# A change to a kernel

A Trainium2 kernel in raw Bass. Each change is traced through the code before it is run; then its result is given, and at the end why.

## The inputs

From the reference program:

~~~python
D_MODEL = 1024
BATCH = 1
SEQ = 1024
DEPTH = 1
HEAD_DIM = 64
DIL_GROUPS = ((128, 1), (512, 4), (2048, 16))
N_DIL_GROUPS = 3
A_HEADS_PER_GROUP = 4
A_HEADS = N_DIL_GROUPS * A_HEADS_PER_GROUP
A_WIDTH = A_HEADS * HEAD_DIM
A_OUT = A_HEADS_PER_GROUP * HEAD_DIM
SB_HEADS = 8
SB_WIDTH = SB_HEADS * HEAD_DIM
BLOCK = 128
ROPE_THETA = 10000.0
MEM_LEN = 256
X_HEADS = 4
X_HEAD_DIM = 128
X_WIDTH = X_HEADS * X_HEAD_DIM
D_FF = ((8 * D_MODEL // 3 + 127) // 128) * 128
CONV_WIDTH = 3
EPS = 1e-6
IN_COLS = 3 * A_WIDTH + 3 * SB_WIDTH + 2 * D_MODEL
CHUNK = 64
N_META = 16
Q_BLOCK = 128
NEG_INF = -1e30
ROPE_BASE = 10000.0
FOX_HEADS = 8
FOX_HEAD_DIM = D_MODEL // (2 * FOX_HEADS)
FOX_WIDTH = FOX_HEADS * FOX_HEAD_DIM
MLA_HEADS = 8
MLA_NOPE_DIM = 64
MLA_ROPE_DIM = 32
MLA_V_DIM = D_MODEL // (2 * MLA_HEADS)
MLA_Q_RANK = D_MODEL // 4
MLA_KV_RANK = D_MODEL // 8
MLA_QK_DIM = MLA_NOPE_DIM + MLA_ROPE_DIM
MLA_WIDTH = MLA_HEADS * MLA_V_DIM
D_IN = sum(IN_SPLITS)
def setup_inputs(seed=0):
    out = dict(first_inputs(seed))
    for name, value in second_inputs(seed + 1).items():
        if name != "x":
            out[name + "_2"] = value
    return out
def setup_inputs(seed=0):
    import zlib
    import numpy as np
    out = dict(_drawn_inputs(seed))
    spreads = {}
    factors = {'ln_mix_g': 3.94,
     'b_gate': 8.0,
     'ln_x_g': 8.0,
     'ln_mem_g': 8.0,
     'q_norm_2': 6.078,
     'kv_norm_2': 3.896,
     'ln_ffn_g': 5.76,
     'conv_b': 6.079}
    for name, (base, spread) in spreads.items():
        noise = np.random.default_rng([zlib.crc32(name.encode()), seed]).standard_normal(out[name].shape)
        drawn = base * np.exp(spread * noise) if base else spread * noise
        out[name] = __import__('jax').numpy.asarray(drawn.astype(out[name].dtype))
    for name, factor in factors.items():
        out[name] = (out[name] * factor).astype(out[name].dtype)
    return out
~~~

## The kernel

This version passes the check below. Parts that the changes do not touch are left out, as marked.

~~~python
from contextlib import ExitStack
import concourse.bass as bass
from concourse import mybir
F32 = mybir.dt.float32
F32R = mybir.dt.float32r
BF16 = mybir.dt.bfloat16
ACT = mybir.ActivationFunctionType
ALU = mybir.AluOpType
AX_X = mybir.AxisListType.X
P = 128
D = 1024
C = D // P
T = 1024
NT = T // P
HALF = 512
MEM = 256
META = 16
# ... lines 18 to 27 left out
NEG = -1e30
# ... lines 29 to 82 left out
def a_order():
    out, unit = [], 0
    banks = [(g, u) for g in range(A_GROUPS) for u in range(4 if g < 2 else 2)]
    for h in range(2):
        for x, (g, u) in enumerate(banks):
# ... lines 88 to 97 left out
    for h in range(2):
        for x, (g, u) in enumerate(banks):
# ... lines 100 to 106 left out
                unit += 1
            if (h, x) == (0, 6):
                out.append(("row", 1))
    out += [("pv",) + w for w in second[-2:]]
    return out
A_LAST = (3, 3, 1)
def key_cuts():
    cuts = []
    for t in range(NT):
        end = META + (t + 1) * P
        parts = -(-end // HALF)
        step = -(-end // (4 * parts)) * 4
        cuts.append([(k, min(step, end - k)) for k in range(0, end, step)])
    return cuts
KEY_CUTS = key_cuts()
TWO = ((0, 0, META + P), (1, META + P, META + 2 * P))
def pair_order(metas=True):
    out, unit = ([("k", 0), ("v", 1), ("vtm", 2)], 3) if metas else ([], 0)
    chunks = [(t, c) for t in range(2, NT) for c in range(len(KEY_CUTS[t]))]
    blocks = [(hf, j) for hf in range(2) for j in range(-1, 4 + 4 * hf)]
    first = [[("p1two", h)] + [("p1", h, t, c) for t, c in chunks] for h in range(2)]
    n = 0
    def emit(*what):
        nonlocal unit
        out.append(what + (unit,))
        unit += 1
    def second(h, x, riders):
        nonlocal n
        half, j = blocks[x]
        emit("p2", h, half, j, n)
        n += 1
        for what in riders:
            emit(*what)
        if n >= 2:
            out.append(("lo", n - 2))
        if n >= LAG + 1:
            out.append(("pv",) + (lambda m: (m // 14,) + blocks[m % 14] + (m,))(n - LAG - 1))
    for what in first[0]:
        emit(*what)
    for what in first[1][:2]:
        emit(*what)
    emit("mt", 0)
    for what in first[1][2:7]:
        emit(*what)
    rest = first[1][7:]
    for x in range(14):
        second(0, x, rest[x:x + 1])
        if x == 10:
            emit("mt", 1)
    for x in range(14):
        second(1, x, [])
    out.append(("lo", 27))
    for m in range(28 - LAG, 28):
        out.append(("pv", 1) + blocks[m % 14] + (m,))
    assert unit == (FOX_UNITS if metas else MLA_UNITS)
# ... lines 162 to 167 stand in the diff
def x_order():
    out, unit = [], 0
    for what in (("s", 0, 0), ("s", 0, 1), ("s", 0, 2), ("s", 0, 3), ("s", 1, 0), ("s", 1, 1), ("t", 0, 0),
                 ("s", 1, 2), ("t", 0, 1), ("pv", 0, 0), ("s", 1, 3), ("t", 1, 0), ("pv", 0, 1), ("t", 1, 1),
                 ("pv", 1, 0), ("pv", 1, 1)):
        out.append(what + (unit,))
        unit += {"s": 1, "t": 2, "pv": 0}[what[0]]
    assert unit == X_UNITS
    return out
X_UNITS = 16
def program(nc, a, out):
    st_load = Stage(None, 1, ["x"] * 11, 0, 0)
    st_nmem = Stage(st_load, 1, [], 0, 0)
    st_kv = Stage(st_nmem, 1, list("wwwwo"), 0, 8)
    st_nmix = Stage(st_kv, 1, [], 0, 0)
    A_JOBS = list("wwwwwwwwwx") + ["o"] * 6
    A_UNITS = 10 + 10 + 2 + 20
    st_a = [Stage(st_nmix, 1, A_JOBS, A_UNITS, 9)]
    st_a.append(Stage(st_a[0], 1, A_JOBS, A_UNITS, 9))
    st_sb = Stage(st_a[1], 2, list("wwwxo") * 2, 48, 6)
    st_g0 = Stage(st_sb, 1, list("wwxw"), 0, 3)
    st_g = Stage(st_g0, 7, list("w") + list("xxxxxxxw") + list("wxw"), 0, 4)
    st_g1 = Stage(st_g, 1, list("xxxxxxxw"), 0, 1)
    st_nx = Stage(st_g1, 1, [], 0, 0)
    X_JOBS = list("wwoo") + list("xxxw") * 2
    st_x = [Stage(st_nx, 1, X_JOBS, X_UNITS, 4)]
    st_x.append(Stage(st_x[0], 1, X_JOBS, X_UNITS, 4))
    st_nf = Stage(st_x[1], 1, [], 0, 0)
    st_f0 = Stage(st_nf, 1, list("wwww"), 0, 4)
    st_ffn = Stage(st_f0, D_FF // 256 - 1, list("w") + list("xxxw") * 2 + list("www"), 0, 6)
    st_f1 = Stage(st_ffn, 1, list("xxxw") * 2, 0, 2)
    st_nfin = Stage(st_f1, 1, [], 0, 0)
    st_nprem = Stage(st_nfin, 1, [], 0, 0)
    st_gt0 = Stage(st_nprem, 1, ["w", "w"] + ["x"] * 8, 0, 2)
    st_gt = Stage(st_gt0, 3, ["w", "w"], 0, 2)
    st_log = Stage(st_gt, 1, ["w"], 1, 1)
    st_fox = Stage(st_log, 1, list("wwwxoo") * 4, 4 * FOX_UNITS, 12)
    st_lat = Stage(st_fox, 1, list("wwww"), 1, 4)
    st_nq = Stage(st_lat, 1, [], 0, 0)
    st_nkv = Stage(st_nq, 1, [], 0, 0)
    st_nkvm = Stage(st_nkv, 1, [], 0, 0)
    st_mla = Stage(st_nkvm, 4, [], MLA_UNITS, 2)
    st_out = Stage(st_mla, 1, [], 0, 16)
    last = st_out
    NTILES = last.w0 + last.iters * last.tiles
    scratch_c = nc.dram_tensor("decay_rows", (2, 8, T + META), F32, kind="Internal").ap()
    scratch_t = nc.dram_tensor("residual_by_token", (T, D), F32, kind="Internal").ap()
    scratch_h = nc.dram_tensor("residual_spill", (P, C * T), F32, kind="Internal").ap()
    with ExitStack() as ctx:
        def sem(name):
            return ctx.enter_context(nc.semaphore(name))
        def sb(name, shape, dt=F32, where=ctx):
            return where.enter_context(nc.sbuf_tensor(name, shape, dt))
        h_at = -(-nc.sbuf_base // 32) * 32
        hT = sb("hT", [P, C, T])
        NH = sb("NH", [P, C, T + META], F32R)
        nl_at = -(-nc.sbuf_base // 32) * 32
        NL = sb("NL", [P, C, T + META], F32R)
# ... lines 226 to 231 left out
        identb = masks[:, 0, :]
# ... lines 233 to 237 left out
        m_mla, m_mlaT = masks[:, 8, :], masks[:, 9, :]
# ... lines 239 to 358 left out
        PL = [over_h(f"probs_low{n}", [P, HALF]) for n in range(4)]
# ... lines 360 to 365 left out
        rot_parts, rot_q = (nc.alloc_sbuf_tensor_at(n, [P, T], F32, offset=over[0] + k * T * 4)
                            for k, n in enumerate(("rotation_parts", "rotated_queries")))
        chunk = lambda t_, c, n: t_[:, c:c + 1, 0:n].rearrange("p a b -> p (a b)")
        QH, QL = ([[chunk(t_, 4 * s_ + h, T) for h in range(2)] for s_ in range(2)] for t_ in (NH, NL))
        KH, KL = ([[chunk(t_, 4 * s_ + 2 + h, T + META) for h in range(2)] for s_ in range(2)] for t_ in (NH, NL))
# ... lines 371 to 382 left out
        w_high = sem("w_high_ready")
        w_ready = sem("w_ready")
# ... lines 385 to 424 left out
        m_job, km_hi, vm_in, m_set, m_filled, m_u, m_den, m_rec, m_mul = (
# ... lines 426 to 483 left out
        NORM = {}
# ... lines 485 to 502 left out
        def square_at(name, c):
            sq_, nrm_ = NORMS[name][6:8]
            for n, group in enumerate(SUMMED.get(name, ())):
# ... lines 506 to 550 left out
        def norm_sums(pe, name, c):
            st, src, width, _, d, dst, sq_, nrm_ = NORMS[name]
            call, base, split, squares = NORM[name]
# ... lines 554 to 570 left out
        def norm_pe(pe, name, first=0):
            st, src, width, _, d, dst, sq_, nrm_ = NORMS[name]
            call, base, split, squares = NORM[name]
# ... lines 574 to 580 left out
        def norm_rows(pe, name):
            st, src, width, _, d, dst, sq_, nrm_ = NORMS[name]
            call, base = NORM[name][0:2]
            nt, rows = max(width // P, 1), min(width, P)
            pe.wait_ge(n_rs, call + 1)
            if base:
                pe.wait_ge(n_tmp, base)
# ... lines 588 to 592 left out
        def norm_dve(dve, name):
            st, src, width, g_, d, dst, sq_, nrm_ = NORMS[name]
            call, base, split, squares = NORM[name]
# ... lines 596 to 636 left out
        def busy(o, n):
            for _ in range(n):
                nc.tensor.matmul(o, identb, masks[:, 0:4, :].rearrange("p a b -> p (a b)"), start=True, stop=True)
# ... lines 640 to 643 left out
        def dense(pe, st, i, k, w, xh, xl, kc=C, width=T, ready=None, at=0, step=P, meta=None, parts=None,
                  last_half=None, between={}):
            slot = (st.w0 + w) % 2
            pe.wait_ge(w_ready, st.tile(i, w) + 1)
            wait_pair(pe, st, i, k)
            part = lambda t, c: t[slot][:, at + c * step:at + c * step + P]
# ... lines 650 to 658 left out
            for h0 in range(0, width, HALF):
# ... lines 660 to 662 left out
                for c in range(kc):
                    if (h0, c) in between:
                        between[h0, c]()
                    if ready is not None and h0 == 0:
                        pe.wait_ge(parts or n_lo, ready + c + 1)
# ... lines 668 to 670 left out
        def dense_meta(pe, st, k, w, u):
            slot = (st.w0 + w) % 2
            pe.wait_ge(w_ready, st.tile(0, w) + 1)
            wait_bank(pe, st, 0, u)
            for x in (2, 0, 1):
# ... lines 676 to 679 left out
                for c in range(C):
                    cs = slice(c * P, (c + 1) * P)
# ... lines 682 to 696 left out
        def dense2(pe, st, i, k, w, ready, parts=None, apart=1):
            for x in range(2):
                pe.wait_ge(w_ready, st.tile(i, w + x) + 1)
# ... lines 700 to 702 left out
            for c, x in order:
                pe.wait_ge(parts or n_lo, ready + c + 1)
                if True:
                    slot, cs = (st.w0 + w + x) % 2, slice(c * P, (c + 1) * P)
# ... lines 707 to 711 left out
        def update(pe, st, i, k0, w0, xh, xl, kc, norm=None, last_half=None):
            per = C // kc
            for f in range(C):
                dense(pe, st, i, k0 + f, w0 + f // per, xh, xl, kc=kc, at=(f % per) * P, step=per * P,
# ... lines 716 to 734 left out
        def load_parts(sp, st, i, w, before, parts):
            slot = (st.w0 + w) % 2
            sp.wait_ge(w_ready, st.tile(i, w) - 1)
            sp.nop(nofuse=True)
            for dst, src in parts[:-1]:
                sp.dma_start(dst(w_raw[slot]), src).then_inc(w_part, 16)
            sp.wait_ge(w_part, (before + len(parts) - 1) * 16)
            sp.nop(nofuse=True)
            dst, src = parts[-1]
# ... lines 744 to 746 left out
        def load_tile(sp, st, i, w, *parts):
            slot = (st.w0 + w) % 2
            if not (isinstance(i, int) and st.tile(i, w) < 2):
                sp.wait_ge(w_ready, st.tile(i, w) - 1)
                sp.nop(nofuse=True)
            for first, n, src in parts:
                kc = src.shape[1]
                sp.dma_start(w_raw[slot][:, first:first + kc * n].rearrange("p (c n) -> p c n", c=kc),
                             src).then_inc(w_landed[slot], 16 // len(parts))
# ... lines 756 to 787 left out
        def _(sp):
# ... lines 789 to 809 left out
            for p in range(2):
                A = st_a[p]
                for g in range(A_GROUPS):
                    for n, first in enumerate((QA, KA, VA)):
# ... lines 814 to 823 left out
            with sp.Fori(0, SB.iters) as i:
                for q in range(2):
                    for n, first in enumerate((QB, KB, VB)):
# ... lines 827 to 874 left out
            def fox_tiles(pb):
                for n, first in enumerate((FQ, FK, FV)):
# ... lines 877 to 919 left out
            for pm in range(4):
# ... lines 921 to 925 left out
                for h in range(2):
                    wait_unit_freed(sp, MLA, pm, m_turn[h])
                    for x, part in enumerate((mtH, mtL)):
                        sp.dma_start(QL[pm % 2][h][ROWS + x:ROWS + x + 1, :].bitcast(F32).rearrange("o (a b) -> o a b", b=P),
# ... lines 930 to 932 left out
                if n == 3:
                    sp.wait_ge(p_o, 9)
                    sp.dma_start(g_post[:, :], a["norm_post_2"].broadcast_to([P, D])).then_inc(g_rows, 16)
            for t in range(NT):
                sp.wait_ge(out_ready, t + 1)
                sp.dma_start(out[t * P:(t + 1) * P, :], yF[:, t, :]).then_inc(out_stored[t % 2], 16)
            for n in range(2):
                sp.wait_ge(out_stored[n], 16 * NT // 2)
        @block.gpsimd
        def _(pool):
            def split(slot, n):
                pool.nop(nofuse=True)
                nc.gpsimd.tensor_copy(WH[slot][:, :], w_raw[slot][:, :]).then_inc(w_high, 1)
                pool.wait_ge(w_high, n + 1)
                nc.gpsimd.tensor_tensor(WL[slot][:, :], w_raw[slot][:, :], WH[slot][:, :].bitcast(F32),
                                        ALU.subtract).then_inc(w_ready, 1)
            for slot in range(2):
                pool.wait_ge(w_landed[slot], 16)
                split(slot, slot)
            def tiles(first, last):
                with pool.Fori(first // 2, last // 2) as i:
                    for slot in range(2):
                        pool.wait_ge(w_landed[slot], i * 16 + 16)
                        pool.wait_ge(tile_done, i * 2 + (slot - 1))
                        split(slot, i * 2 + slot)
            ahead = SB.w0 + 2
            tiles(2, ahead)
            with pool.Fori(0, SB.iters) as i:
                for q in range(2):
                    for k in range(3):
                        n, slot = ahead + 3 * q + k, (ahead + 3 * q + k) % 2
                        pool.wait_ge(w_landed[slot], i * 48 + 16 * (n // 2 + 1))
                        pool.wait_ge(tile_done, i * 6 + (n - 1))
                        split(slot, i * 6 + n)
                    n0 = i * 48 + (24 * q + 4)
                    pool.wait_ge(s_zero, i * 2 + (q + 1))
                    for n in range(24):
                        h, half, j, chain, step_ = SBU[n]
                        c0 = sb_first(n)
                        pool.wait_ge(s_sp, n0 + (n + 1))
                        pool.wait_ge(s_tri, n0 + (n + 1))
                        pool.wait_ge(s_acc, n0 + n)
                        pool.nop(nofuse=True)
                        if j:
                            acc = accS[chain][:, c0:HALF]
                            nc.gpsimd.tensor_tensor(acc, acc, xS[n % 4][:, c0:HALF], ALU.add).then_inc(s_acc, 1)
                        else:
                            nc.gpsimd.sem_inc(s_acc, 1)
            third = MLA.w0 + 2
            def one(n):
                pool.wait_ge(w_landed[n % 2], 16 * (n // 2 + 1))
                pool.wait_ge(tile_done, n - 1)
                split(n % 2, n)
            assert third % 2 == 1
            tiles(ahead + 12, third - 1)
# ... lines 988 to 999 stand in the diff
                pool.wait_ge(m_u, 4 * pm + 3 + half)
                pool.nop(nofuse=True)
                nc.gpsimd.tensor_tensor(uF[:, hs], uF[:, hs], dF[:, hs], ALU.mult).then_inc(m_mul, 1)
                pool.wait_ge(m_mul, 2 * pm + half + 1)
                r = nc.gpsimd.tensor_tensor(oT[:, pm + 4, hs], oT[:, pm + 4, hs], uF[:, hs], ALU.mult)
                if half:
# ... lines 1006 to 1011 stand in the diff
                finish(pm, 0)
                finish(pm, 1)
            one(third + 8)
            tiles(third + 9, NTILES)
            if NTILES % 2:
                pool.wait_ge(w_landed[0], 16 * (NTILES // 2 + 1))
                pool.wait_ge(tile_done, NTILES - 2)
                split(0, NTILES - 1)
        @block.scalar
        def _(act):
            def row_squares(k):
                act.wait_ge(x_landed[k], 16)
                if k >= 2:
                    act.wait_ge(n_ss, k - 1)
                nc.scalar.activation(sq[k % 2][:, :], rows_of[k][:, :], ACT.Square, accum_out=square_sums[:, k:k + 1])\
                    .then_inc(n_ss, 1)
            def turned_in(k):
                wait_done(act, XS, 0, k)
                nc.scalar.activation(hT[:, :, (k - 2) * P:(k - 1) * P], pair[XS.slot(k)].rearrange("p (c n) -> p c n", c=C),
                                     ACT.Copy).then_inc(job_free[XS.slot(k)], 1)
            def key_parts(i):
                wait_done(act, KV, 0, i)
                nc.scalar.activation(xkT[:, i, :], pair[KV.slot(i)][:, 0:MEM], ACT.Copy).then_inc(job_free[KV.slot(i)], 1)
            row_squares(0)
            row_squares(1)
            act.wait_ge(eps_set, 1)
            std_by_token(act, "mem")
            for c in range(C):
                if c % 2 == 0:
                    turned_in(2 + c // 2)
                else:
                    row_squares(2 + c // 2)
                norm_high(act, "mem", c)
            for k in range(6, 10):
                row_squares(k)
            std_by_token(act, "mix")
            for c in range(C):
                if c < 4:
                    key_parts(c)
                if c == 6:
                    act.wait_ge(tile_done, KV.tile(0, 8))
                    nc.scalar.activation(xv[:, :, :], pair[KV.slot(4)].rearrange("p (t n) -> p t n", t=2),
                                         ACT.Copy).then_inc(job_free[KV.slot(4)], 1)
                norm_high(act, "mix", c)
            nc.scalar.preload_act_table_set("natural_log_exp_and_others")
            act.wait_ge(spilled, 16)
            for p in range(2):
                A = st_a[p]
                for g in range(A_GROUPS):
                    for x in range(2):
                        n, k = 6 * p + 2 * g + x, 3 * g + x
                        wait_done(act, A, 0, k)
                        if n:
                            act.wait_ge(a_q, n)
                        nc.scalar.activation(plain[:, :], pair[A.slot(k)], ACT.Copy).then_inc(job_free[A.slot(k)], 1)
# ... lines 1067 to 1069 left out
                        for q4 in range(4):
                            o, s_ = 32 * q4, 32 * (q4 ^ 1)
                            nc.scalar.activation(swap[o:o + 32, :], plain[s_:s_ + 32, :], ACT.Copy).then_inc(a_swap, 1)
# ... lines 1073 to 1176 left out
            for p in range(2):
# ... lines 1178 to 1202 left out
                def out_high(h, half):
                    hs = slice(half * HALF, (half + 1) * HALF)
# ... lines 1205 to 1306 left out
            for pb in range(4):
# ... lines 1308 to 1315 left out
                for h in range(2):
                    for src, part in decay_keys(FOX, J + 1, U, slice(HD * h, HD * h + HD)):
# ... lines 1318 to 1320 left out
                last, first = third_parts(FOX, J + 2, U + 1, slice(0, P))
# ... lines 1322 to 1351 left out
            def k_rope_high():
                act.wait_ge(kr_sum, 1)
                for h in range(2):
                    nc.scalar.activation(KH[0][h][HD:96, META:META + T], uF[0:32, :], ACT.Copy).then_inc(kr_hi, 1)
            def m_heads(to, src, high, rows=HD):
                for h in range(2):
                    nc.scalar.activation(to(h), src[rows * h:rows * h + rows, :], ACT.Copy).then_inc(high, 1)
            def m_high(pm, j):
                s, src = pm % 2, m_slot(pm, j)
                if j == QP:
                    act.wait_ge(q_rot, pm + 1)
                    m_heads(lambda h: QH[s][h][HD:96, :], rot_q, q_rh, 32)
                    return
                act.wait_ge(m_job, 5 * pm + j + 1)
                if j == QN:
                    m_heads(lambda h: QH[s][h][0:HD, :], src, q_nope)
                elif j == KN:
                    m_heads(lambda h: KH[s][h][0:HD, META:META + T], src, k_nope)
                elif j == KVM:
                    m_heads(lambda h: KH[s][h][0:HD, 0:META], src[:, 0:META], km_hi)
# ... lines 1372 to 1382 left out
            def m_numerators(pm, h, half):
                hs = slice(half * HALF, (half + 1) * HALF)
# ... lines 1385 to 1393 left out
            for pm in range(4):
                pb = pm + 4
                m_high(pm, VN)
                if pm == 0:
                    act.wait_ge(m_qk, 2)
                    for h in range(2):
                        for k_ in (KH, KL):
# ... lines 1401 to 1454 left out
        def _(dve):
# ... lines 1456 to 1501 left out
            def rope(A, p, k, dst, g):
# ... lines 1503 to 1508 left out
                for to, rows in dst:
                    r = nc.vector.tensor_tensor(to[rows, :].rearrange("p (r a) -> p r a", r=dil),
# ... lines 1511 to 1552 left out
            def gather(A, k, h, g):
# ... lines 1554 to 1556 left out
                for dst, s_ in ((acc_u[u0:u0 + HD, :], u0), (acc_d[u0:u0 + HD, :], d0)):
                    src = x[s_:s_ + HD, :]
# ... lines 1559 to 1565 left out
            q_dst = lambda g: [(qA[g][h], slice(HD * h, HD * h + HD)) for h in range(2)]
            k_dst = lambda g: [(kA[g], slice(0, P))]
# ... lines 1568 to 1610 left out
            with dve.Fori(0, SB.iters) as i:
                for q in range(2):
# ... lines 1613 to 1615 left out
                    for h in range(2):
                        rows = slice(HD * h, HD * h + HD)
# ... lines 1618 to 1669 left out
            for p in range(2):
# ... lines 1671 to 1693 left out
                def out_low(h, half):
                    hs, m = slice(half * HALF, (half + 1) * HALF), 4 * p + 2 * h + half
# ... lines 1696 to 1791 left out
            for h in range(2):
                nc.vector.memset(m3[h][:, :, :], NEG)
# ... lines 1794 to 1813 left out
            def attend_dve(st, i, q, pb, out_chunk):
# ... lines 1815 to 1821 left out
                for what in PO:
# ... lines 1823 to 1844 left out
                    elif what[0] in ("p1", "p1two"):
# ... lines 1846 to 1848 left out
                        if what[0] == "p1two":
                            for t, at, n in TWO:
                                r = nc.vector.tensor_reduce(m3[h][:, t, 0:1], bank[b][:, at:at + n], AX_X, ALU.max)
                        else:
                            t, c = what[2], what[3]
                            n = KEY_CUTS[t][c][1]
# ... lines 1855 to 1880 left out
            for pb in range(4):
# ... lines 1882 to 1885 left out
                for h in range(2):
                    dve.wait_ge(f_kh, pb * 6 + (3 * h + 3))
                    for n, (src, part) in enumerate(decay_keys(FOX, J + 1, U, slice(HD * h, HD * h + HD))):
# ... lines 1889 to 1902 left out
            def k_rope(src, done, lo, n, parts, free):
                done()
                nc.vector.tensor_tensor(parts[0][0:32, 0:n], src[0:32, 0:n], rope_m[0:32, lo:lo + n], ALU.mult)
                nc.vector.tensor_tensor(parts[1][0:32, 0:n], src[HD:96, 0:n], rope_m[HD:96, lo:lo + n], ALU.mult)\
# ... lines 1907 to 1917 left out
            def k_rope_meta():
# ... lines 1919 to 1925 left out
                for h in range(2):
                    r = nc.vector.tensor_copy(KH[0][h][HD:96, 0:META], meta_parts[0][0:32, :])
                r.then_inc(r_dve, 1)
                dve.wait_ge(r_dve, 2)
                for h in range(2):
                    quadrants_apart(nc.vector.tensor_tensor(KL[0][h][HD:96, 0:META], meta_parts[0][0:32, :],
                                                            KH[0][h][HD:96, 0:META].bitcast(F32), ALU.subtract))
            def k_rope_low(h):
                dve.wait_ge(kr_hi, h + 1)
                quadrants_apart(nc.vector.tensor_tensor(KL[0][h][HD:96, META:META + T], uF[0:32, :],
                                                        KH[0][h][HD:96, META:META + T].bitcast(F32), ALU.subtract))
# ... lines 1937 to 1946 left out
            def m_low(pm, j, h):
                s, src = pm % 2, m_slot(pm, j)[HD * h:HD * h + HD, :]
                if j == QN:
                    dve.wait_ge(q_nope, 2 * pm + h + 1)
                    r = nc.vector.tensor_tensor(QL[s][h][0:HD, :], src, QH[s][h][0:HD, :].bitcast(F32), ALU.subtract)
                elif j == QP:
                    dve.wait_ge(q_rh, 2 * pm + h + 1)
                    quadrants_apart(nc.vector.tensor_tensor(QL[s][h][HD:96, :], rot_q[32 * h:32 * h + 32, :],
                                                            QH[s][h][HD:96, :].bitcast(F32), ALU.subtract))
                    return
                elif j == KN:
                    dve.wait_ge(k_nope, 2 * pm + h + 1)
                    r = nc.vector.tensor_tensor(KL[s][h][0:HD, META:META + T], src, KH[s][h][0:HD, META:META + T].bitcast(F32), ALU.subtract)
                else:
                    dve.wait_ge(km_hi, 2 * pm + h + 1)
                    r = nc.vector.tensor_tensor(KL[s][h][0:HD, 0:META], src[:, 0:META],
                                                KH[s][h][0:HD, 0:META].bitcast(F32), ALU.subtract)
# ... lines 1964 to 1980 left out
            def m_denominators(pm, h, half):
                hs = slice(half * HALF, (half + 1) * HALF)
# ... lines 1983 to 1986 left out
            def m_invert(pm, eighth):
                qs = slice(eighth * P, (eighth + 1) * P)
                dve.wait_ge(m_den, 4 * pm + 3 + eighth // 4)
                nc.vector.reciprocal(dF[:, qs], dF[:, qs]).then_inc(m_rec, 1)
# ... lines 1991 to 2005 left out
            for pm in range(4):
                pb, seen = pm + 4, 0
                for what in PM:
# ... lines 2009 to 2031 left out
                    elif what[0] in ("p1", "p1two"):
# ... lines 2033 to 2035 left out
                        if what[0] == "p1two":
                            for t, at, n in TWO:
                                r = nc.vector.tensor_reduce(m3[h][:, t, 0:1], bank[b][:, at:at + n], AX_X, ALU.max)
                        else:
                            t, c = what[2], what[3]
                            n = KEY_CUTS[t][c][1]
# ... lines 2042 to 2064 left out
            for half in range(2):
                hs = slice(half * HALF, (half + 1) * HALF)
# ... lines 2067 to 2099 left out
        def _(pe):
# ... lines 2101 to 2119 left out
            for w in range(4):
                slot = (KV.w0 + 4 + w) % 2
                pe.wait_ge(w_ready, KV.tile(0, 4 + w) + 1)
# ... lines 2123 to 2130 left out
            for p in range(2):
# ... lines 2132 to 2137 left out
                def turn_values(g):
                    wait_freed(pe, A, 0, 3 * g + 2)
                    if g < 2:
                        if 2 * p + g:
                            pe.wait_ge(a_vfree, 2 * p + g)
                        to, done = turned_v, a_turn
                    else:
                        wait_pair(pe, A, 0, 9)
                        to, done = pair[A.slot(9)], job_done
                    for t in range(NT):
                        mm = nc.tensor.transpose(to[:, t * P:(t + 1) * P], vtmp[:, t * P:(t + 1) * P], ident)
# ... lines 2149 to 2156 left out
                for what in a_order():
                    if what[0] == "p1":
# ... lines 2159 to 2163 left out
                        for x in range(per):
                            t = per * u + x
                            q_ = qA[g][h][:, t * P:(t + 1) * P]
                            if g == 2:
                                o, ks, mk = b[:, x * P:(x + 1) * P], t * P, m_pair
                            elif t % (NT // A_DIL[g]) == 0:
                                o, ks, mk = b[:, x * 256 + P:x * 256 + 256], t * P, m_own
                            else:
                                o, ks, mk = b[:, x * 256:x * 256 + 256], (t - 1) * P, m_band
                            nc.tensor.matmul(o, q_, kA[g][:, ks:(t + 1) * P], start=True, stop=False)
                            mm = nc.tensor.matmul(o, identb, mk, start=False, stop=True)
# ... lines 2175 to 2182 left out
                    elif what[0] == "p2":
# ... lines 2184 to 2190 left out
                        for x in range(per):
# ... lines 2192 to 2203 left out
                            nc.tensor.matmul(o, identb, mk, start=False, stop=False)
# ... lines 2205 to 2207 left out
                    elif what[0] == "pv":
# ... lines 2209 to 2221 left out
                        for x in range(per):
                            t = per * u + x
                            v_ = vA[g][:, t, 0:P] if h == 0 else vA[g][:, t, HD:MW]
                            own = pA[m % 3][:, x * P:(x + 1) * P] if g == 2 else pA[m % 3][:, x * 256:x * 256 + P]
                            mm = nc.tensor.matmul(y[:, t * P:(t + 1) * P], v_, own,
# ... lines 2227 to 2232 left out
            with pe.Fori(0, SB.iters) as i:
                for q in range(2):
# ... lines 2235 to 2238 left out
                    def scores(n):
# ... lines 2240 to 2242 left out
                        ks, qs = slice(j * P, (j + 1) * P), slice(half * HALF + c0, (half + 1) * HALF)
                        o = bank[SB.bank(U + n)]
                        diag = j // 4 == half
                        nc.tensor.matmul(o[:, c0:HALF], sK[h][:, ks], sQ[h][:, qs], start=True, stop=False,
                                         skip_group_check=True)
                        mm = nc.tensor.matmul(o[:, c0:HALF], sKH[:, ks], sQL[h][:, qs], start=False, stop=not diag,
                                              skip_group_check=True)
                        if diag:
                            mm = nc.tensor.matmul(o[:, c0:c0 + P], identb, m_sb, start=False, stop=True,
# ... lines 2252 to 2301 left out
            def branches(st, i, k, w):
                dense(pe, st, i, k, w, YH[:, 0:2, :], YL[:, 0:2, :], kc=2)
                dense(pe, st, i, k + 1, w, YH[:, 2:6, :], YL[:, 2:6, :], kc=4, at=256)
# ... lines 2305 to 2318 left out
            for p in range(2):
# ... lines 2320 to 2325 left out
                for what in XO:
# ... lines 2327 to 2342 left out
                    else:
                        if x == 0:
                            wait_pair(pe, X, 0, 2 + h)
                        hs = slice(x * HALF, (x + 1) * HALF)
# ... lines 2347 to 2381 left out
            def attend_pe(st, i, q, pb, first_pass, second_pass, m_q, m_k, k_v, k_u, ready, rows_gap):
                U = FOX_UNITS * q
                def passes(o, parts, more):
                    for n, (l, r) in enumerate(parts):
                        mm = nc.tensor.matmul(o, l, r, start=(n == 0), stop=(n == len(parts) - 1 and not more))
                    return mm
                for what in PO:
# ... lines 2389 to 2392 left out
                    if what[0] == "p1two":
                        ready(h)
                        wait_bank(pe, st, i, U + unit)
                        for t, at, n in TWO:
                            passes(b[:, at:at + n], first_pass(h, slice(t * P, (t + 1) * P), slice(0, n)), True)
                            mm = nc.tensor.matmul(b[:, at + n - P:at + n], identb, m_q, start=False, stop=True)
                        mm.then_inc(unit_done, 1)
                    elif what[0] == "p1":
                        t, c = what[2], what[3]
                        k, n = KEY_CUTS[t][c]
                        wait_bank(pe, st, i, U + unit)
                        own = c == len(KEY_CUTS[t]) - 1
                        mm = passes(b[:, 0:n], first_pass(h, slice(t * P, (t + 1) * P), slice(k, k + n)), own)
                        if own:
                            mm = nc.tensor.matmul(b[:, n - P:n], identb, m_q, start=False, stop=True)
# ... lines 2408 to 2412 left out
                    elif what[0] == "p2":
# ... lines 2414 to 2418 left out
                        own = j >= 0 and j // 4 == half
                        c0 = (j % 4) * P if own else 0
                        ks, rows = (slice(0, META), META) if j < 0 else (slice(META + j * P, META + (j + 1) * P), P)
                        qs = slice(half * HALF + c0, (half + 1) * HALF)
                        mm = passes(b[0:rows, c0:HALF], second_pass(h, ks, qs), own)
                        if own:
                            mm = nc.tensor.matmul(b[:, c0:c0 + P], identb, m_k, start=False, stop=True)
                        mm.then_inc(unit_done, 1)
                    elif what[0] == "pv":
# ... lines 2428 to 2435 left out
                        vc = slice(0, P) if h == 0 else slice(HD, MW)
# ... lines 2437 to 2442 left out
            for pb in range(4):
# ... lines 2444 to 2459 left out
                attend_pe(FOX, 0, pb, pb,
                          lambda h, qs, ks: ((QS[h][:, qs], KS[h][:, ks]), (QX[h][0:ROWS, qs], KX[h][0:ROWS, ks])),
                          lambda h, ks, qs: ((KS[h][:, ks], QS[h][:, qs]), (KX[h][:, ks], QX[h][:, qs])),
# ... lines 2463 to 2471 left out
            dense(pe, LAT, 0, 1, 1, NH, NL)
            wait_bank(pe, LAT, 0, 0)
            dense(pe, LAT, 0, 2, 2, NH, NL, meta=(bank[LAT.bank(0)], 0, l_meta), between={
                (0, 4): lambda: norm_sums(pe, "q", 0), (HALF, 0): lambda: norm_sums(pe, "q", 1),
                (HALF, 6): lambda: norm_rows(pe, "q")})
            dense(pe, LAT, 0, 3, 3, NH, NL, between={
                (0, 4): lambda: norm_sums(pe, "kv", 0), (HALF, 1): rope_meta, (HALF, 3): lambda: norm_rows(pe, "kv"),
                (HALF, 6): lambda: norm_sums(pe, "kvm", 0)})
            def m_project(pm, j):
                o = m_slot(pm, j)
                before = {QN: (m_free[VN], pm), QP: (m_free[QN], pm + 1), KN: (m_free[QP], pm + 1),
                          KVM: (m_free[KN], pm + 1), VN: (m_free[KVM], pm + 1)}[j]
                if pm == 0:
                    before = {QN: (job_free[LAT.slot(2)], LAT.jobs_before(0, 2) + 1),
                              QP: (job_free[LAT.slot(3)], LAT.jobs_before(0, 3) + 1),
                              KN: (m_free[QN], 1), KVM: (m_free[QP], 1), VN: (m_free[KN], 1)}[j]
                    pe.wait_ge(n_lo, {QN: NORM["q"][2] + 2, QP: NORM["q"][2] + 2, KN: NORM["kv"][2] + 1,
                                      KVM: NORM["kvm"][2] + 1, VN: NORM["kv"][2] + 1}[j])
                pe.wait_ge(*before)
                s0, s1 = MLA.tile(pm, 0) % 2, MLA.tile(pm, 1) % 2
                if j in (QN, KN):
                    pe.wait_ge(w_ready, MLA.tile(pm, 0) + 1)
                else:
                    pe.wait_ge(w_ready, MLA.tile(pm, 1) + 1)
                late = slice(256, 256 + P)
                if j in (QN, QP, KN):
                    s, cs = (s1 if j == QP else s0), ((0,) if j == KN else (0, 1))
                    xh, xl = (kvH, kvL) if j == KN else (cqH, cqL)
                    for h0 in (0, HALF):
                        for c in cs:
                            ws = late if j == KN else slice(c * P, (c + 1) * P)
                            mm = three(o[:, h0:h0 + HALF], WH[s][:, ws], WL[s][:, ws], xh[:, c, h0:h0 + HALF],
                                       xl[:, c, h0:h0 + HALF], c == cs[0], c == cs[-1])
                elif j == KVM:
                    three(o[:, 0:META], WH[s0][:, late], WL[s0][:, late], kvH[:, 0, T:T + META], kvL[:, 0, T:T + META], True, True)\
                        .then_inc(tile_done, 1)
                    mm = three(o[0:META, HALF:HALF + P], kvH[:, 0, T:T + META], kvL[:, 0, T:T + META], WH[s1][:, late],
                               WL[s1][:, late], True, True)
                else:
                    for t in range(NT):
                        ts = slice(t * P, (t + 1) * P)
                        mm = three(o[:, ts], kvH[:, 0, ts], kvL[:, 0, ts], WH[s1][:, late], WL[s1][:, late], True, True)
                    mm.then_inc(tile_done, 1)
                    pe.wait_ge(tile_done, MLA.tile(pm, 1) + 1)
                    nc.tensor.sem_inc(m_job, 1)
                    return
                mm.then_inc(m_job, 1)
            m_project(0, QN)
            m_project(0, QP)
            norm_rows(pe, "kvm")
            m_project(0, KN)
            m_project(0, KVM)
            wait_bank(pe, MLA, 0, 0)
            busy(bank[MLA.bank(0)], 20)
            for pm in range(4):
# ... lines 2527 to 2538 stand in the diff
                            (QH[s][h][:, qs], KL[s][h][:, ks]))
                def second_pass(h, ks, qs):
                    return ((KH[s][h][:, ks], QH[s][h][:, qs]), (KH[s][h][:, ks], QL[s][h][:, qs]),
                            (KL[s][h][:, ks], QH[s][h][:, qs]))
                for what in PM:
                    if what[0] == "lo":
                        continue
                    h, unit = what[1], what[-1]
                    b = bank[MLA.bank(unit)]
                    if what[0] == "p1two":
# ... lines 2549 to 2559 stand in the diff
                        k, n = KEY_CUTS[t][c]
# ... lines 2561 to 2570 stand in the diff
                        wait_bank(pe, MLA, pm, unit)
                        nc.tensor.transpose(b[0:NT, 0:P], mN[h][:, :], ident).then_inc(unit_done, 1)
                    elif what[0] == "p2":
                        _, h, half, j, n, unit = what
                        if pm < 3 and n in M_JOB:
                            m_project(pm + 1, M_JOB[n])
                        pe.wait_ge(p_rows[h], pb * 32 + 32)
                        wait_bank(pe, MLA, pm, unit)
                        own = j >= 0 and j // 4 == half
# ... lines 2580 to 2588 stand in the diff
                        if j < 0:
                            before = 4 * pm + 2 * h + half - 1
                            if before > 0:
                                pe.wait_ge(m_u, before)
                                pe.wait_ge(m_den, before)
                            elif half == 0:
                                pe.wait_ge(m_free[KVM], 1)
                        if n == 0:
                            pe.wait_ge(m_free[VN], pm + 1)
                        pe.wait_ge(p_lo, pb * 28 + (n + 3))
                        c0 = (j % 4) * P if j >= 0 and j // 4 == half else 0
                        vc = slice(0, P) if h == 0 else slice(HD, MW)
                        rows, t = (META, NT) if j < 0 else (P, j)
                        o = pair[SU][:, half * HALF + c0:(half + 1) * HALF]
                        ph, pl = (t_[n % 4][0:rows, c0:HALF] for t_ in (PH, PL))
                        nc.tensor.matmul(o, VH[0:rows, t, vc], ph, start=(j < 0), stop=False)
                        nc.tensor.matmul(o, VH[0:rows, t, vc], pl, start=False, stop=False)
                        nc.tensor.matmul(o, VL[0:rows, t, vc], ph, start=False, stop=(j == 3 + 4 * half)).then_inc(p_pv, 1)
            pe.wait_ge(m_u, 16)
            pe.wait_ge(m_den, 16)
            pe.wait_ge(m_free[VN], 4)
            for k in range(2):
                wait_pair(pe, OUT, 0, k)
            for u in range(4):
                wait_bank(pe, OUT, 0, u)
            busy(bank[0], 6)
            for g in range(2):
                for c in range(C):
                    n = C * g + c
                    slot = (OUT.w0 + n) % 2
                    pe.wait_ge(w_ready, OUT.tile(0, n) + 1)
                    pe.wait_ge(o_low, c + 1)
                    for b in range(4):
                        if g and c == 0:
                            pe.wait_ge(y_taken[b // 2], b % 2 + 1)
                        ts = slice((4 * g + b) * P, (4 * g + b + 1) * P)
                        for h0 in (0, HALF):
                            o, hs = by_token[b][:, h0:h0 + HALF], slice(h0, h0 + HALF)
                            nc.tensor.matmul(o, NH[:, c, ts], WH[slot][:, hs], start=(c == 0), stop=False)
                            nc.tensor.matmul(o, NH[:, c, ts], WL[slot][:, hs], start=False, stop=False)
                            mm = nc.tensor.matmul(o, NL[:, c, ts], WH[slot][:, hs], start=False, stop=(c == C - 1))
                        if c == C - 1 and b < 3:
                            mm.then_inc(y_done, 1)
                    mm.then_inc(tile_done, 1)
_INS = ["x", "mem", "ln_mix_g", "w_in", "b_gate", "w_branch_a", "w_branch_b", "w_out", "ln_x_g", "ln_mem_g", "w_xq",
        "w_xkv", "w_xo", "ln_ffn_g", "w_up", "conv_w", "conv_b", "w_down", "ln_f_g", "meta_2", "norm_pre_2",
        "norm_post_2", "w_in_2", "b_f_2", "q_norm_2", "w_uq_2", "kv_norm_2", "w_ukv_2", "w_out_2"]
def vectors(inputs):
    import numpy as np
    cols = [np.asarray(inputs[n]).reshape(-1, P).T for n in (
        "ln_mix_g", "ln_x_g", "ln_mem_g", "ln_ffn_g", "ln_f_g", "norm_pre_2", "norm_post_2", "b_gate", "conv_w",
        "conv_b", "q_norm_2", "kv_norm_2")]
    b_f = np.zeros((P, 1), np.float32)
    b_f[0:8, 0] = np.asarray(inputs["b_f_2"])[0]
    return np.concatenate(cols + [b_f], axis=1)
def constants():
# ... lines 2645 to 2649 left out
    neg = lambda m: np.where(m, 0.0, NEG).astype(np.float32)
    same = row // 64 == col // 64
    masks = np.concatenate([
        np.eye(P, dtype=np.float32),
# ... lines 2654 to 2669 left out
def kernel(**inputs):
# ... lines 2671 to 2675 left out
    for name, value in [(n, inputs[n]) for n in _INS] + [("vecs", vectors(inputs))] + sorted(constants().items()):
        value = np.ascontiguousarray(value)
        arrays[f"in_{name}"] = value
        views[name] = nc.dram_tensor(f"in_{name}", value.shape, mybir.dt.from_np(value.dtype),
# ... lines 2680 to 2684 left out
~~~

## The check

Each version is built for the chip and then run in the instruction-level simulator with its race detector on. The run must end, and the outputs must be finite and agree with the reference within bounds. A version can fail by a data race, a semaphore race, a deadlock, NaN or inf, wrong values, a read of memory that it has not written, or a refusal by the build. The simulator fills memory that was never written with NaN and refuses most reads of bytes that still belong to an earlier tile.

## Change 1, to the kernel above

~~~diff
--- before.py
+++ after.py
@@ -162,6 +162,8 @@
     return out
 LAG = 3
 MLA_UNITS, FOX_UNITS = 56, 59
+CHUNK = 64
+FILLS = 7
 THIRD = 348
 QN, QP, KN, KVM, VN = range(5)
 ROWS = 126
@@ -988,12 +990,28 @@
             one(third - 1)
             pool.wait_ge(tile_done, LAT.tile(0, 4))
             pool.wait_ge(w_ready, third)
-            for s_ in range(2):
-                for h in range(2):
-                    for n, (to, value) in enumerate(((KH, 1.0), (KL, 0.0), (QH, 0.0), (QL, 0.0))):
-                        pool.wait_ge(m_filled, 8 * s_ + 4 * h + n) if s_ + h + n else None
-                        nc.gpsimd.memset(to[s_][h][96:P, :].bitcast(F32), value).then_inc(m_filled, 1)
-            pool.wait_ge(m_filled, 16)
+            def fill(s_, h):
+                steps, blocks = KH[s_][h][96:P, :], QH[s_][h][96:P, :]
+                at = FILLS * (2 * s_ + h)
+                nc.gpsimd.memset(KL[s_][h][96:P, :].bitcast(F32), 0.0).then_inc(m_filled, 1)
+                pool.wait_ge(m_filled, at + 1)
+                nc.gpsimd.memset(QL[s_][h][96:P, :].bitcast(F32), 0.0).then_inc(m_filled, 1)
+                pool.wait_ge(m_filled, at + 2)
+                nc.gpsimd.memset(steps.bitcast(F32), 1.0).then_inc(m_filled, 1)
+                pool.wait_ge(m_filled, at + 3)
+                nc.gpsimd.affine_select(steps, steps.bitcast(F32), [[1, T + META]], ALU.is_ge, 0.0,
+                                        base=-(META + CHUNK + P * (NT - 1)), channel_multiplier=P).then_inc(m_filled, 1)
+                pool.wait_ge(m_filled, at + 4)
+                nc.gpsimd.memset(blocks.bitcast(F32), NEG).then_inc(m_filled, 1)
+                pool.wait_ge(m_filled, at + 5)
+                nc.gpsimd.affine_select(blocks, blocks.bitcast(F32), [[1, T]], ALU.is_ge, 0.0,
+                                        base=-P * (NT - 1), channel_multiplier=P).then_inc(m_filled, 1)
+                pool.wait_ge(m_filled, at + 6)
+                nc.gpsimd.affine_select(blocks, blocks.bitcast(F32), [[-1, T]], ALU.is_ge, 0.0,
+                                        base=P * (NT - 1) + CHUNK - 1, channel_multiplier=-P).then_inc(m_filled, 1)
+                pool.wait_ge(m_filled, at + FILLS)
+            fill(0, 0)
+            fill(0, 1)
             def finish(pm, half):
                 hs = slice(half * HALF, (half + 1) * HALF)
                 pool.wait_ge(m_rec, 8 * pm + 4 * half + 4)
@@ -1006,6 +1024,9 @@
                     r.then_inc(p_o, 1)
             one(third)
             one(third + 1)
+            pool.wait_ge(w_ready, third + 2)
+            fill(1, 0)
+            fill(1, 1)
             for pm in range(3):
                 one(third + 2 * pm + 2)
                 one(third + 2 * pm + 3)
@@ -2527,12 +2548,12 @@
                 pb, s = pm + 4, pm % 2
                 pe.wait_ge(m_qk, 2 * pm + 1)
                 if pm < 2:
-                    pe.wait_ge(m_filled, 8 * pm + 4)
+                    pe.wait_ge(m_filled, FILLS * (2 * pm + 1))
                 if pm == 1:
                     pe.wait_ge(m_set, 4)
-                def passes(o, parts, more):
+                def passes(o, parts):
                     for n, (l, r) in enumerate(parts):
-                        mm = nc.tensor.matmul(o, l, r, start=(n == 0), stop=(n == len(parts) - 1 and not more))
+                        mm = nc.tensor.matmul(o, l, r, start=(n == 0), stop=(n == len(parts) - 1))
                     return mm
                 def first_pass(h, qs, ks):
                     return ((QH[s][h][:, qs], KH[s][h][:, ks]), (QL[s][h][0:ROWS, qs], KH[s][h][0:ROWS, ks]),
@@ -2549,11 +2570,10 @@
                         if h:
                             pe.wait_ge(m_qk, 2 * pm + 2)
                             if pm < 2:
-                                pe.wait_ge(m_filled, 8 * pm + 8)
+                                pe.wait_ge(m_filled, FILLS * (2 * pm + 2))
                         wait_bank(pe, MLA, pm, unit)
                         for t, at, n in TWO:
-                            passes(b[:, at:at + n], first_pass(h, slice(t * P, (t + 1) * P), slice(0, n)), True)
-                            mm = nc.tensor.matmul(b[:, at + n - P:at + n], identb, m_mla, start=False, stop=True)
+                            mm = passes(b[:, at:at + n], first_pass(h, slice(t * P, (t + 1) * P), slice(0, n)))
                         mm.then_inc(unit_done, 1)
                     elif what[0] == "p1":
                         t, c = what[2], what[3]
@@ -2561,10 +2581,7 @@
                         if (pm, h, t, c) == (0, 0, 3, 0):
                             m_project(0, VN)
                         wait_bank(pe, MLA, pm, unit)
-                        own = c == len(KEY_CUTS[t]) - 1
-                        mm = passes(b[:, 0:n], first_pass(h, slice(t * P, (t + 1) * P), slice(k, k + n)), own)
-                        if own:
-                            mm = nc.tensor.matmul(b[:, n - P:n], identb, m_mla, start=False, stop=True)
+                        mm = passes(b[:, 0:n], first_pass(h, slice(t * P, (t + 1) * P), slice(k, k + n)))
                         mm.then_inc(unit_done, 1)
                     elif what[0] == "mt":
                         pe.wait_ge(p_neg, pb * 2 + (h + 1))
@@ -2580,9 +2597,7 @@
                         c0 = (j % 4) * P if own else 0
                         ks, rows = (slice(0, META), META) if j < 0 else (slice(META + j * P, META + (j + 1) * P), P)
                         qs = slice(half * HALF + c0, (half + 1) * HALF)
-                        mm = passes(b[0:rows, c0:HALF], second_pass(h, ks, qs), own)
-                        if own:
-                            mm = nc.tensor.matmul(b[:, c0:c0 + P], identb, m_mlaT, start=False, stop=True)
+                        mm = passes(b[0:rows, c0:HALF], second_pass(h, ks, qs))
                         mm.then_inc(unit_done, 1)
                     else:
                         _, h, half, j, n = what
~~~

### Trace

1. The diff, in order.
- Constants: `CHUNK = 64`, `FILLS = 7`.
- Pool, first site: the sixteen one-shot memsets of rows 96 to 127 of `KH`, `KL`, `QH`, `QL` become `fill(s_, h)`. It has seven instructions on `m_filled`, three of them `affine_select`. It is called here for set 0.
- Pool, second site: `fill(1, 0)` and `fill(1, 1)` move behind `one(third + 1)` and a wait on `w_ready`.
- PE: the waits on `m_filled` become 7, 14, 21, 28. `passes` loses `more`.
- PE: the mask matmuls with `m_mla` and `m_mlaT` disappear from "p1two", "p1" and "p2", and the last product now closes the group.

2. Semaphore counts. `at = FILLS * (2 * s_ + h)` gives 0, 7, 14, 21. In `fill(0, 0)` the waits read 1, 2, 3, 4, 5, 6, 7 after each increment. In `fill(1, 1)` they read 22 to 28. PE waits `FILLS * (2 * pm + 1)`, which is 7 for pm 0 and 21 for pm 1. At the second head it waits 14 and 28. Each value means that the fill for exactly that set and head is complete. Every increment comes from Pool, one after another, each waited for, so no other increment can meet a wait.

3. Does each write follow the previous one? The Trainium skill (GPSIMD Engine Reference) warns that consecutive Pool instructions are not a barrier across cores. Here every memset is followed by a completion wait before the in-place `affine_select` on the same bytes. Rows 96 to 127 also stay with the same cores. The order is closed.

4. Does the move of set 1 close a cycle? `one(third)` waits `tile_done >= third - 1`, where `third = MLA.w0 + 2`. That means MLA tile 0 is finished, which `m_project(0, KVM)` signals before the pm loop. `one(third + 1)` waits `tile_done >= third`, which `m_project(0, VN)` supplies at (pm, h, t, c) = (0, 0, 3, 0). To arrive there PE needs `m_filled >= 7` and banks for "p1two" and the units of t = 2, all with h = 0. `fill(0, 0)` precedes both `one` calls on Pool. Head 1 needs 14, supplied by `fill(0, 1)`, also earlier. After `one(third + 1)`, `w_ready` reaches `third + 2`, so the new wait ends by Pool's own split. PE needs 21 only at pm = 1, after all of pm = 0. Pool reaches those fills without anything from pm = 1. There is no cycle.

5. Could late fills of set 1 collide with others? Set 1 is chunks 4 to 7 of `NH` and `NL`. LAT's dense reads of them end before `pool.wait_ge(tile_done, LAT.tile(0, 4))`. During pm = 0, PE's attention reads set 0. `m_heads` writes `QH[1]` rows 0:64 and 64:96; `m_low` writes rows 0:64 and 64:96 of `QL`. SP's DMA into rows `ROWS + x`, 126 and 127, of `QL[1][h]` waits for the turned unit of pm 1. PE issues that unit after waits 21 (h = 0) and 28 (h = 1), so it cannot be overwritten by the memset. The ACT copies behind `m_set` are in omitted lines (from 1401), so their rows cannot be read. The printed `m_set` wait stays, and nothing printed puts them in rows 96 and above.

6. What do the rows hold? Let p be 0 to 31 within the slice.
- `steps` keeps 1.0 where k - (16 + 64 + 896) + 128p >= 0. For p = 0, k >= 976. For p = 4, k >= 464. For p = 7, k >= 80. For p >= 8 the base is at least 48, so all stay 1.0.
- `blocks` keeps NEG where q >= 896 - 128p and q <= 959 - 128p. For p = 0 that is 896 to 959; for p = 4, 384 to 447; for p = 7, 0 to 63. For p = 8 the second test is -q - 65 >= 0, never true, so 0.0.

The product is therefore NEG exactly for a query in the first 64 of block b = 7 - p with key column at least 16 + 128b + 64.

7. Does this equal the removed mask? The reference's `CHUNK` is 64 and the mask constants (2654 to 2669) are left out. The name pair `m_mla`/`m_mlaT`, distinct from FOX's operands, fits a chunk-level mask: first half of a block barred from the second half. Under it the new form agrees. In "p1two" t = 0 covers keys 0:144, masked from 80 for queries 0 to 63; t = 1 covers 0:272, masked from 208 for queries 128 to 191. At t = 7 the last cut ends at 1040, masked from 976. Previously `b[:, n - P:n]` covered the same last 128 keys.

8. "p2": with half = 1, j = 5, `c0` is 128, keys 656:784, queries 640:1024. Block 5 first half is 640 to 703, with threshold 16 + 640 + 64 = 720, so only key rows 64 to 127 in the first 64 columns are masked. Later queries have thresholds at 848 or above, beyond these keys. For j = -1, keys 0:16 are below 80, so meta keys are never masked. For j < 4 with half = 1 nothing is masked. No stray masking.

9. Do the extra products spoil anything? NEG in `QH` also meets `KL` rows 96 and above, which are 0.0, giving a signed zero, not NaN. `QL` rows 96 to 125 are 0.0. Rows 126 and 127 of `KH` are p = 30, 31, still 1.0, so the row maximum carried in `QL` is still added once in `second_pass`, and first pass still stops `QL` at `ROWS`. `QH` is 0.0 there. Magnitude is 1e30, inside fp32; rounding of NEG is harmless since the exponential is zero anyway. One NEG per pair means no overflow.

10. Groups and persistence. `start=(n == 0)` and `stop` on the last of three parts leave each group complete, and `then_inc(unit_done, 1)` is on that last matmul. In "p1two" `mm` is the t = 1 result; matmuls complete in order by the Trainium skill (TensorE: Matmul & The Clock Gate), so t = 0 is done too. For pm = 2 and 3 the rows 96 to 125 are reused; printed writers touch only rows below 96 and 126, 127. The mask survives.

11. Legality of the new operands. `affine_select` runs on Pool, SBUF to SBUF, 32 partitions from 96, fp32 in and F32R out, with patterns 1040 and 1024 equal to the widths of `KH` and `QH`. The Trainium skill does not say whether the channel multiplier counts from the slice's first partition. If counted from 0 absolute, the rows would carry no mask and the values would be wrong. Counting by the operand's own channel is the natural reading, and the constants are written for it.

12. Weighing. Counts, the moved fills and coverage all close. The riskiest new access is `fill(1, h)` running beside pm = 0, closed by `pe.wait_ge(m_filled, FILLS * (2 * pm + 1))` and its head 1 twin. What remains is the channel origin and the unseen mask constants. The forecast is a pass, with wrong values as the leading alternative.

Verdict before the run: it passes the check (chance of passing: 79 in 100).

### Result

The version passed the check.

## Why change 1 passed

A near version failed with a data race:

~~~text
RaceCondition: Serialization hazard (Pool instruction with Q7 core 6 writing SBUF partitions 96-111 then Pool instruction with Q7 core 0 writing SBUF partitions 96-111): the earlier instruction is Pool instruction #446 and engine Pool is only synchronized with Pool instructions through #445 when the current instruction issues; two Q7 cores both reading, or both writing, the same 16 SBUF partitions at the same time can corrupt data and hang the Pool engine (seen on trn2 hardware). Make the Pool engine wait for the earlier instruction's completion before it issues the current one.
Earlier instruction:
[cut]
~~~

From that version to this one:

~~~diff
--- before.py
+++ after.py
@@ -995,10 +995,14 @@
                 at = FILLS * (2 * s_ + h)
                 nc.gpsimd.memset(KL[s_][h][96:P, :].bitcast(F32), 0.0).then_inc(m_filled, 1)
+                pool.wait_ge(m_filled, at + 1)
                 nc.gpsimd.memset(QL[s_][h][96:P, :].bitcast(F32), 0.0).then_inc(m_filled, 1)
+                pool.wait_ge(m_filled, at + 2)
                 nc.gpsimd.memset(steps.bitcast(F32), 1.0).then_inc(m_filled, 1)
-                nc.gpsimd.memset(blocks.bitcast(F32), NEG).then_inc(m_filled, 1)
-                pool.wait_ge(m_filled, at + 4)
+                pool.wait_ge(m_filled, at + 3)
                 nc.gpsimd.affine_select(steps, steps.bitcast(F32), [[1, T + META]], ALU.is_ge, 0.0,
                                         base=-(META + CHUNK + P * (NT - 1)), channel_multiplier=P).then_inc(m_filled, 1)
+                pool.wait_ge(m_filled, at + 4)
+                nc.gpsimd.memset(blocks.bitcast(F32), NEG).then_inc(m_filled, 1)
+                pool.wait_ge(m_filled, at + 5)
                 nc.gpsimd.affine_select(blocks, blocks.bitcast(F32), [[1, T]], ALU.is_ge, 0.0,
                                         base=-P * (NT - 1), channel_multiplier=P).then_inc(m_filled, 1)
@@ -1021,4 +1025,5 @@
             one(third)
             one(third + 1)
+            pool.wait_ge(w_ready, third + 2)
             fill(1, 0)
             fill(1, 1)
~~~

The place most likely to break is the handover from full-height splits to fills on rows 96 to 127. The settled rule, borne out by the message, is that Q7 cores count from the operand's start partition. The split's `WL[slot][:, :]` subtract starts at 0, so core 6 writes partitions 96-111. The memset on `KL[s_][h][96:P, :]` starts at 96, so core 0 writes those same partitions.

In the near version `fill(1, 0)` followed `one(third + 1)` with nothing between. The message's core 6 then core 0, both writing 96-111, fits that subtract (likely #446) and the first memset of `fill(1, 0)`. The added `pool.wait_ge(w_ready, third + 2)` waits for the subtract's own increment: tiles 0 to `third + 1` give `third + 2`. The old kernel had the same protection at its single site, `pool.wait_ge(w_ready, third)` after `one(third - 1)`, and it still guards `fill(0, 0)`.

In the other direction, `pool.wait_ge(m_filled, at + FILLS)` ends each fill before the next split. The waits added inside `fill` separate operands that all start at 96, so the same cores serve them; they do not match this core pair. The product of `steps` and `blocks` also reproduces the removed mask closely enough for the check.

On a chip. No chip run of this version is shown, and a pass in the simulator leaves that open.

The trace in hindsight. The forecast was right. Steps 6 to 8 decided the values; their thresholds recount to 976, 464 and 80, and 720 for block 5. The core handover was never tested: step 3 weighed ordering only inside `fill`, where all operands start at 96, and step 4 took `pool.wait_ge(w_ready, third + 2)` only as a possible deadlock. Step 12 then named a PE wait as the closing line. Step 7 rested on left-out mask constants, step 5 partly on the left-out `m_set` copies, and step 11 guessed the channel origin; the pass settles these for the simulator only.

To carry over. When Pool work on a slice starting at partition 96 is moved behind Pool work on all 128 partitions, check for a completion wait at each handover, counting cores from each operand's start partition.
